# A change to a kernel

A Trainium2 kernel in raw Bass. Each change is traced through the code before it is run; then its result is given, and at the end why.

## The inputs

From the reference program:

~~~python
D_MODEL = 1024
BATCH = 1
SEQ = 256
DEPTH = 1
GRID_W = 64
CTX_LEN = 256
MIX_W = D_MODEL
GDN_W = MIX_W // 2
GDN_DK = 128
GDN_DV = 128
GDN_HEADS = GDN_W // GDN_DV
SSM_W = MIX_W - GDN_W
SSM_HEADDIM = 64
SSM_HEADS = SSM_W // SSM_HEADDIM
SSM_GROUPS = 2
SSM_STATE = 128
SHORT_CONV = 3
CHUNK = 64
D_FF = ((8 * D_MODEL // 3 + 127) // 128) * 128
FFN_CONV = 3
EPS = 1e-6
GDN_SPLITS = (GDN_HEADS * GDN_DK, GDN_HEADS * GDN_DK, GDN_HEADS * GDN_DV, GDN_W, 2 * GDN_HEADS, 2 * GDN_HEADS)
SSM_SPLITS = (SSM_W, SSM_W, SSM_GROUPS * SSM_STATE, SSM_GROUPS * SSM_STATE, 2 * SSM_HEADS)
IN_DIM = sum(GDN_SPLITS) + sum(SSM_SPLITS)
GDN_CONV_CH = 2 * GDN_HEADS * GDN_DK + GDN_HEADS * GDN_DV
SSM_CONV_CH = SSM_W + 2 * SSM_GROUPS * SSM_STATE
HEAD_DIM = 64
MIX_WIDTH = D_MODEL
A_HEADS = MIX_WIDTH // (2 * HEAD_DIM)
A_KV_HEADS = max(1, A_HEADS // 4)
B_HEADS = MIX_WIDTH // HEAD_DIM - A_HEADS
A_WIDTH = A_HEADS * HEAD_DIM
A_KV_WIDTH = A_KV_HEADS * HEAD_DIM
TOP_K = 2
def setup_inputs(seed=0):
    out = dict(first_inputs(seed))
    for name, value in second_inputs(seed + 1).items():
        if name != "x":
            out[name + "_2"] = value
    return out
def setup_inputs(seed=0):
    import zlib
    import numpy as np
    out = dict(_drawn_inputs(seed))
    spreads = {}
    factors = {'ffn_conv_b': 3.762,
     'q_norm_g_2': 3.066,
     'k_norm_g_2': 4.416,
     'out_norm_a_g_2': 11.465,
     'out_norm_b_g_2': 11.508,
     'router_group_b_2': 12.219,
     'router_expert_b_2': 22.27,
     'final_norm_g_2': 7.333,
     'norm2_g_2': 4.668}
    for name, (base, spread) in spreads.items():
        noise = np.random.default_rng([zlib.crc32(name.encode()), seed]).standard_normal(out[name].shape)
        drawn = base * np.exp(spread * noise) if base else spread * noise
        out[name] = jnp.asarray(drawn.astype(out[name].dtype))
    for name, factor in factors.items():
        out[name] = (out[name] * factor).astype(out[name].dtype)
    return out
~~~

## The kernel

This version passes the check below. Parts that the changes do not touch are left out, as marked.

~~~python
import math
from contextlib import ExitStack
import concourse.bass as bass
from concourse import mybir
P = 128
D = 1024
L = 256
T = L // P
KD = D // P
EPS = 1e-6
GH, SH, SG, SP_ = 4, 8, 2, 64
FF = 2816
# ... lines 13 to 21 stand in the diff
GRID = 64
WQ, WK, WV, WZG = 0, 512, 1024, 1536
WZS, WXS, WBC = 2064, 2576, 3088
ROWS = {}
_at = 0
for _name, _n in (("b_ada", 48), ("norm1", 8), ("norm2", 8), ("gconv", 36), ("sconv", 24), ("sconvb", 8),
                  ("mixg", 8), ("n1b", 8), ("outab", 8), ("n2b", 8), ("fconv", 9 * KF), ("fconvb", KF)):
# ... lines 29 to 31 left out
assert _at <= NROWS
RV = {}
_at = 0
for _name, _n in (("dtb", 24), ("alog", 24), ("ssmD", 8), ("qn", 64), ("kn", 64), ("rb", 36)):
# ... lines 36 to 38 left out
CO = {}
# ... lines 40 to 45 left out
def build(nc, ap, out):
    f32, i32 = mybir.dt.float32, mybir.dt.int32
    ACT, ALU, AX = mybir.ActivationFunctionType, mybir.AluOpType, mybir.AxisListType.X
    MUL, ADD, SUB = ALU.mult, ALU.add, ALU.subtract
    stack = ExitStack()
    with stack:
        sems = {}
        def S(name):
            if name not in sems:
                sems[name] = stack.enter_context(nc.semaphore(name))
            return sems[name]
        ring = stack.enter_context(nc.sbuf_tensor("ring", [P, 6 * 4096], f32))
        A = stack.enter_context(nc.sbuf_tensor("arena", [P, ARENA], f32))
        units = stack.enter_context(nc.sbuf_tensor("units", [P, NU + 2], i32))
        ps = [stack.enter_context(nc.psum_tensor(f"bank{i}", [P, 512], f32)) for i in range(8)]
        top = [0]
        def take(n, at=None):
# ... lines 63 to 68 left out
        C = lambda k, n: co[:, CO[k]:CO[k] + n]
        ident, ones = C("ident", P), C("ones", P)
# ... lines 71 to 74 left out
        V = lambda k, i, n=1: col[:, ROWS[k] + i:ROWS[k] + i + n]
        rowv = take(NRV)
        R = lambda k, n: rowv[:, RV[k]:RV[k] + n]
# ... lines 78 to 80 left out
        stat = take(32)
        rstd = take(32)
# ... lines 83 to 85 left out
        def lay(at, n):
            assert F0 + at + n <= ARENA, (at, n)
            return A[:, F0 + at:F0 + at + n]
        def tiles(v, t):
            return v.rearrange("p (t n) -> p t n", t=t)
# ... lines 91 to 128 left out
        xh, hT2 = tiles(lay(13824, 2048), 2), tiles(lay(15872, 2048), KD)
        fa, fs = [lay(17920 + L * i, L) for i in range(2)], [lay(18432 + L * i, L) for i in range(2)]
        junk = lay(18944, 1024)
        n2row = lay(19968, D)
# ... lines 133 to 141 left out
        prT = [lay(12288 + 512 * i, 512).rearrange("p (k t q) -> p k t q", k=2, t=2) for i in range(2)]
        bias = tiles(lay(13312, 512), 2)
        qkT = tiles(scratch(0, 26 * L), 26)
        uT = hT2
        u2, u2T = tiles(lay(0, 2048), 2), hT2
# ... lines 147 to 163 stand in the diff
                return 512, [g + 12 * a + 4 + i for a in range(3)], None, kT[:, i, :]
            if i < 8:
                return 512, [g + 12 * a + 4 + i for a in range(3)], None, csilu[i % 3]
            if i < 12:
                return 512, [s + 8 * a + i - 8 for a in range(3)], ROWS["sconvb"] + i - 8, csilu[i % 3]
            if i < 14:
                return 512, [s + 8 * a + i - 8 for a in range(3)], ROWS["sconvb"] + i - 8, BT[:, i - 12, :]
            if i < 16:
                return L, [s + 8 * a + i - 8 for a in range(3)], ROWS["sconvb"] + i - 8, CT[:, i - 14, :]
            return L, [g + 12 * a + i - 16 for a in range(3)], None, qT[:, i - 16, :]
# ... lines 174 to 196 left out
        def heads(v, n, e):
            return v.rearrange("p (h e) -> p h e", h=n, e=e)
        def wide(v, n):
            return v.unsqueeze(2).to_broadcast([P, v.shape[1], n])
        def each(v, h):
            return v.unsqueeze(1).to_broadcast([P, h, v.shape[1]])
        def rope(kind, t):
            at = CO["rope"] + (kind * T + t) * 2 * HD
# ... lines 205 to 242 left out
        def _(sp):
# ... lines 244 to 261 left out
                for s, (sem, n) in enumerate((("eg_ps", 1), ("eg_ps", 1), ("eu_ps", 1), ("eu_ps", 1),
                                              ("yn_ps", 2), ("yn_ps", 2))):
# ... lines 264 to 267 left out
            npairs = sp.value_load(units[0:1, NU:NU + 1], min_val=NPAIR, max_val=NU // 2)
# ... lines 269 to 276 left out
        def _(g):
# ... lines 278 to 281 left out
            g.dma_start(rowv, ap["rowv"].to_broadcast([P, NRV])).then_inc(S("in_rest"), 16)
# ... lines 283 to 292 left out
            def piece(u, d, kind):
                t = tile_of(u, d)
                if kind == "c":
                    n = 2 * (u - 2) + d + 1
                    g.wait_ge(S("ws_exp"), n)
                    mul(Ws[:, :, :], Ws[:, :, :], each(mask[d], 8)).then_inc(S("ws_mask"), 1)
                    if n > 1:
                        g.wait_ge(S("yd_ps"), n - 1)
                    mul(heads(xdt, 8, SP_), heads(xsN[:, t, :], 8, SP_),
                        wide(dtv[:, t, 12 * d + 4:12 * d + 12], SP_)).then_inc(S("xdt_ready"), 1)
                if kind == "e":
# ... lines 304 to 306 left out
                    mul(heads(xde, 8, SP_), heads(xsN[:, t, :], 8, SP_),
                        wide(dtkd[:, t, 12 * d + 4:12 * d + 12], SP_)).then_inc(S("xde_ready"), 1)
            def strip(u, d, l):
                mul(Mn[d][l % 2], NTu[u % 2][d], each(lvl[d][l], 4)).then_inc(S(f"mn{d}"), 1)
# ... lines 311 to 315 left out
            for u in range(4):
# ... lines 317 to 325 left out
                if u < 3:
# ... lines 327 to 335 left out
                    for d in range(2):
                        strip(u + 1, d, 1)
                        if u >= 1:
                            g.wait_ge(S("prep"), step(u + 1, d, "k"))
                            mul(PTu[(u + 1) % 2][d], PTu[(u + 1) % 2][d], each(mask[d], 4)).then_inc(S(f"pt{d}"), 1)
# ... lines 341 to 343 left out
            for i in range(16):
                mul(dg[i], ident, mod[:, (16 if i < 8 else 32) + i, 0:1].to_broadcast([P, P])).then_inc(S("dg"), 1)
            link_n = 0
            g.wait_ge(S("in2_ev"), 7)
            for t in range(1):
# ... lines 349 to 352 left out
                for a in range(2):
                    mul(r4[:, :, a, :], s4[:, :, 1 - a, :], each(sin[:, 32 * a:32 * a + 32], 16)) \
                        .then_inc(S("pool_rot"), 1)
                link_n += 2
                g.wait_ge(S("pool_rot"), link_n)
                mul(heads(src, 16, HD), heads(src, 16, HD), each(cos, 16)).then_inc(S("pool_rot"), 1)
# ... lines 359 to 370 stand in the diff
            a.dma_start(craw, ap["cc"]).then_inc(S("in_c"), 16)
            a.dma_start(x, ap["x"].rearrange("(t p) n -> p t n", p=P)).then_inc(S("in_x"), 16)
            a.dma_start(ctx, ap["ctx"].rearrange("(t p) n -> p t n", p=P)).then_inc(S("in_ctx"), 16)
            a.wait_ge(S("in_c"), 16)
            a.wait_ge(S("v_early"), 1)
            act(csil[:, :, 0:2], craw, ACT.Silu).then_inc(S("c_silu"), 1)
            def rows_copy(j):
# ... lines 378 to 380 left out
                act(arow[j % 2], ps[2 * (j % 2)][:, :], ACT.Copy).then_inc(S("rows_ev"), 1)
            def rms(k, srcs, space, ready=None):
                for i, s in enumerate(srcs):
                    if k == 0 and i in (0, 2):
                        a.wait_ge(S("in_ctx" if i else "in_x"), 16)
                    if k or i:
                        a.wait_ge(S("rms_sq"), (2 + 2 * k if k else 0) + i)
                    if ready:
                        a.wait_ge(S("x_step"), ready[i])
                    act(space, s, ACT.Square, accum_out=stat[:, i:i + 1]).then_inc(S("rms_sq"), 1)
                a.wait_ge(S("rms_mean"), k + 1)
                act(rstd[:, 0:len(srcs)], stat[:, 0:len(srcs)], ACT.Sqrt).then_inc(S("rms_root"), 1)
# ... lines 393 to 408 left out
            def k_rows(i):
                a.wait_ge(S("tr_ps"), 10 + i + 1)
                act(kN[:, :, i * P:(i + 1) * P], tiles(ps[6 + i % 2][:, :], 4), ACT.Copy).then_inc(S("kn_ev"), 1)
            for i in range(24):
# ... lines 413 to 417 left out
                if i < 20:
# ... lines 419 to 422 left out
                    act(cconv[i % 2][:, 0:n], b[:, 0:n], ACT.Identity, scale=col[:, taps[1]:taps[1] + 1],
                        bias=0.0 if wb is None else col[:, wb:wb + 1]).then_inc(S("conv_a"), 1)
# ... lines 425 to 433 left out
                if i in SQ_AT:
# ... lines 435 to 438 left out
                    act(root[n % 2], ps[3][:, :], ACT.Sqrt, scale=1.0 if n < 4 else float(P),
                        bias=C("eps", 4)[:, 0:1] if n < 4 else C("eps", 4)[:, 1:2]).then_inc(S("kq_root"), 1)
                if i == 21:
# ... lines 442 to 446 left out
                    act(gtmp[:, :, :], gtmp[:, :, :], ACT.Ln, bias=C("eps", 4)[:, 2:3]).then_inc(S("exp_done"), 1)
# ... lines 448 to 473 left out
            for t in range(T):
                a.wait_ge(S("y_gated"), t + 1)
                act((xdt, xde)[t], yacc[:, t, :], ACT.Square, accum_out=stat[:, 8 + t:9 + t]).then_inc(S("y_sq"), 1)
            for n, (c0, c1) in enumerate(((8, 10), (0, 8))):
                a.wait_ge(S("mean"), n + 1)
                act(rstd[:, c0:c1], stat[:, c0:c1], ACT.Sqrt).then_inc(S("root"), 1)
            def columns(nth, dest, scale, bias=None):
                for k in range(KD):
                    a.wait_ge(S("cols_ps"), nth * KD + k + 1)
                    act(dest[:, k, :], ps[2 + k % 2][:, 0:L], ACT.Identity, scale=scale(k),
                        bias=0.0 if bias is None else bias(k)).then_inc(S("cols_ev"), 1)
# ... lines 485 to 487 left out
            a.dma_start(fng1, ap["fng"].to_broadcast([P, D])).then_inc(S("in_rows"), 16)
            a.dma_start(fng2, ap["fng2"].to_broadcast([P, D])).then_inc(S("in_rows"), 16)
            a.dma_start(n2row, ap["n2row"].to_broadcast([P, D])).then_inc(S("in_rows"), 16)
            a.dma_start(bias, ap["bias"].rearrange("(t p) n -> p t n", p=P)).then_inc(S("in_rows"), 16)
# ... lines 492 to 496 left out
            for b in range(KF):
# ... lines 498 to 500 left out
                act(fa[b % 2], ps[b % 2][:, 0:L], ACT.Identity, scale=V("fconv", 4 * KF + b),
                    bias=V("fconvb", b)).then_inc(S("f_mid"), 1)
# ... lines 503 to 508 left out
            def qk_columns(i):
                a.wait_ge(S("qt_ps"), i + 1)
                act(qkT[0:HD, 2 * i:2 * i + 2, :], ps[i % 2][0:HD, :].rearrange("p (h t) -> p h t", h=2),
                    ACT.Copy).then_inc(S("qt_ev"), 1)
            for i, (c0, n) in enumerate(IN2):
                for t in range(T):
                    j = 2 * i + t
                    a.wait_ge(S("in2_ps"), j + 1)
                    act(pj[:, t, c0:c0 + n], ps[4 + j % 4][:, 0:n], ACT.Copy).then_inc(S("in2_ev"), 1)
                    if j == 4:
                        a.wait_ge(S("mean"), 3)
                        act(rstd[:, 0:20], stat[:, 0:20], ACT.Sqrt).then_inc(S("root"), 1)
# ... lines 521 to 525 left out
            def prob_rows(h):
                a.wait_ge(S("pt_ps"), h + 1)
                if h >= 2:
                    a.wait_ge(S("pv_ps"), h - 1)
                act(prT[h % 2], ps[2 + h % 2][:, :].rearrange("p (k t q) -> p k t q", k=2, t=2),
                    ACT.Copy).then_inc(S("pt_ev"), 1)
            for h in range(16):
                a.wait_ge(S("s_max"), h + 1)
                if h >= 2:
                    a.wait_ge(S("pt_ps"), h - 1)
                for t in range(T):
                    src = ps[h % 2][:, t * L:(t + 1) * L] if h < 8 else sc[h % 2][:, t, :]
                    act(pr[h % 2][:, t, :], src, ACT.Exp, scale=SCALE if h < 8 else 1.0,
                        bias=mx[:, h, t:t + 1], accum_out=sm[:, h, t:t + 1]).then_inc(S("s_exp"), 1)
# ... lines 540 to 542 left out
            prob_rows(15)
            a.wait_ge(S("pv_ps"), 16)
            for b in range(4):
                act(sqT[:, 512 * b:512 * b + 512], ps[4 + b][:, :], ACT.Square).then_inc(S("sqT"), 1)
# ... lines 547 to 566 stand in the diff
            pair(0)
            a.wait_ge(S("count_ready"), 1)
            npairs = a.value_load(units[0:1, NU:NU + 1], min_val=NPAIR, max_val=NU // 2)
            with a.Fori(1, npairs) as p:
                pair(p)
            rms(5, [x[:, 0, :], x[:, 1, :]], junk, (16, 18))
        @block.vector
        def _(v):
            tt, ts, stt = nc.vector.tensor_tensor, nc.vector.tensor_scalar, nc.vector.scalar_tensor_tensor
            n = [0]
            def link(ins):
                n[0] += 1
                ins.then_inc(S("dve"), 1)
                v.wait_ge(S("dve"), n[0])
            def rms(k, width=2):
                v.wait_ge(S("rms_sq"), 4 + 2 * k)
                ts(stat[:, 0:width], stat[:, 0:width], 1.0 / D, EPS, MUL, ADD).then_inc(S("rms_mean"), 1)
                v.wait_ge(S("rms_root"), k + 1)
                link(nc.vector.reciprocal(rstd[:, 0:width], rstd[:, 0:width]))
            nc.vector.memset(csil, 0.0).then_inc(S("v_early"), 1)
            rms(0, 4)
            for t in range(4):
                ts(xn[:, t, :], x[:, t, :] if t < 2 else ctx[:, t - 2, :], rstd[:, t:t + 1], None,
                   MUL).then_inc(S("xh"), 1)
            v.wait_ge(S("one_ps"), 1)
# ... lines 592 to 596 left out
            tt(scale1[:, :, :], scale1[:, :, :], wide(V("norm1", 0, 8), 2), MUL).then_inc(S("mod"), 1)
# ... lines 598 to 635 left out
            ts(beta[:, :, :], gx[:, :, 24:32], -1.0, None, MUL).then_inc(S("exp_arg"), 1)
# ... lines 637 to 642 left out
            tt(G[:, :, :], dtv[:, :, :], each(nega, 4), MUL).then_inc(S("v_early"), 1)
# ... lines 644 to 794 left out
            def residual(name, order, gain, before):
                for i, (bank, t, c) in enumerate(order):
                    v.wait_ge(S(name), before + i + 1)
                    xs = x[:, t, 512 * c:512 * c + 512]
                    if gain is None:
                        tt(xs, xs, ps[bank][:, :], ADD).then_inc(S("x_step"), 1)
                    else:
                        link(tt(tmpx[i % 2], ps[bank][:, :], gain[:, 512 * c:512 * c + 512], MUL))
                        tt(xs, xs, tmpx[i % 2], ADD).then_inc(S("x_step"), 1)
# ... lines 804 to 807 left out
            def ffn_hid(b):
                v.wait_ge(S("f_silu"), b + 1)
                v.wait_ge(S("up_ps"), b + 1)
                tt(hid[:, b, :], fs[b % 2], ps[2 + b % 2][:, 0:L], MUL).then_inc(S("f_hid"), 1)
# ... lines 812 to 832 left out
            v.wait_ge(S("x_step"), 8)
            v.wait_ge(S("in_rows"), 64)
            for t in range(T):
                stt(x[:, t, :], x[:, t, :], rstd[:, t:t + 1], fng1, MUL, MUL).then_inc(S("x_step"), 1)
            rms(3)
            v.wait_ge(S("x_step"), 10)
            for t in range(T):
                ts(xh[:, t, :], x[:, t, :], rstd[:, t:t + 1], None, MUL).then_inc(S("xh"), 1)
# ... lines 841 to 844 left out
            ts(stat[:, 0:20], stat[:, 0:20], 1.0 / HD, EPS, MUL, ADD).then_inc(S("mean"), 1)
# ... lines 846 to 869 left out
            v.wait_ge(S("in_rows"), 64)
            def over_sum(h):
                v.wait_ge(S("s_exp"), 2 * h + 2)
                link(nc.vector.reciprocal(sm[:, h, :], sm[:, h, :]))
                for t in range(T):
                    ins = ts(pr[h % 2][:, t, :], pr[h % 2][:, t, :], sm[:, h, t:t + 1], None, MUL)
                ins.then_inc(S("pr"), 1)
            for h in range(16):
                v.wait_ge(S("s_ps"), h + 1)
                if h < 8:
                    link(nc.vector.tensor_reduce(mx[:, h, :], tiles(ps[h % 2][:, :], 2), AX, ALU.max, negate=True))
                    ts(mx[:, h, :], mx[:, h, :], SCALE, None, MUL).then_inc(S("s_max"), 1)
                else:
                    v.wait_ge(S("s_exp"), 2 * h - 2)
                    link(stt(sc[h % 2], tiles(ps[h % 2][:, :], 2), SCALE, bias, MUL, ADD))
                    nc.vector.tensor_reduce(mx[:, h, :], sc[h % 2], AX, ALU.max, negate=True) \
                        .then_inc(S("s_max"), 1)
# ... lines 887 to 893 stand in the diff
                if k % 4 == 0:
                    half = tmpx[0][:, L * (k // 4):L * (k // 4) + L]
# ... lines 896 to 912 stand in the diff
                link(tt(e1, src, wide(top, w), ALU.is_equal))
# ... lines 914 to 1030 stand in the diff
                m[0] = 0
                v.wait_ge(S("sel"), p + 1)
                selection(lambda ins: chain(ins, p), 2 * p, True, "gsel")
                v.wait_ge(S("gsel"), p + 1)
                selection(lambda ins: chain(ins, p), 2 * p + 2, False, "sel")
                assert m[0] == LINKS
# ... lines 1037 to 1043 stand in the diff
            v.wait_ge(S("x_step"), 18)
            for t in range(T):
                stt(x[:, t, :], x[:, t, :], rstd[:, t:t + 1], fng2, MUL, MUL).then_inc(S("out_ready"), 1)
        @block.tensor
        def _(pe):
            mm, tr = nc.tensor.matmul, nc.tensor.transpose
            def rows(j, left, right):
                if j >= 2:
                    pe.wait_ge(S("rows_ev"), j - 1)
                for m in range(2):
                    for g in range(4):
                        ins = mm(ps[2 * (j % 2)][32 * g:32 * g + 32, :], left(2 * g + m), right(2 * g + m),
                                 start=(m == 0), stop=(m == 1), tile_position=(0, 32 * g))
                ins.then_inc(S("rows_ps"), 1)
            def fold(j, at, n):
                pe.wait_ge(S("rows_ev"), j + 1)
                for b in range(4):
                    ins = mm(ps[1][:, at + b * n:at + (b + 1) * n], arow[j % 2][:, b * P:(b + 1) * P],
# ... lines 1062 to 1088 left out
            ins.then_inc(S("one_ps"), 1)
            pe.wait_ge(S("xh"), 4)
# ... lines 1091 to 1229 left out
            def make(u, d, kind):
                t = tile_of(u, d)
                at = slice(t * P, (t + 1) * P)
# ... lines 1233 to 1257 left out
            for u in range(4):
# ... lines 1259 to 1286 left out
                for d in range(2):
                    t = tile_of(u, d)
                    at = slice(t * P, (t + 1) * P)
# ... lines 1290 to 1296 left out
                for d in range(2):
                    t = tile_of(u, d)
                    at = slice(t * P, (t + 1) * P)
# ... lines 1300 to 1308 left out
            def columns(nth, src):
                for k in range(KD):
                    if k >= 2:
                        pe.wait_ge(S("cols_ev"), nth * KD + k - 1)
                    for t in range(T):
                        ins = tr(ps[2 + k % 2][:, t * P:(t + 1) * P], src(k, t), ident)
                    ins.then_inc(S("cols_ps"), 1)
# ... lines 1316 to 1338 left out
            for b in range(KF):
                if b % 4 == 0:
                    wg = arrived(pe, ga_ch[b // 4])
                at = slice((b % 4) * P, (b % 4 + 1) * P)
# ... lines 1343 to 1375 left out
            pe.wait_ge(S("xh"), 8)
            columns(2, lambda k, t: xh[:, t, k * P:(k + 1) * P])
            pe.wait_ge(S("cols_ev"), 24)
# ... lines 1379 to 1406 left out
            def scores(h):
                qi, ki = (h, 8 + h // 4) if h < 8 else (2 + h, 10 + h)
                if h >= 2:
                    pe.wait_ge(S("s_exp"), 2 * (h - 1))
# ... lines 1411 to 1423 left out
            def values(h):
                vc = 640 + HD * (h // 4) if h < 8 else 1792 + HD * (h - 8)
                pe.wait_ge(S("pt_ev"), h + 1)
                e0, c0 = HD * (h % 2), L * (h // 2 % 2)
                for kt in range(2):
                    ins = mm(ps[4 + h // 4][e0:e0 + HD, c0:c0 + L], pj[:, kt, vc:vc + HD],
                             prT[h % 2][:, kt, :, :].rearrange("p t q -> p (t q)"), start=(kt == 0), stop=(kt == 1))
                ins.then_inc(S("pv_ps"), 1)
# ... lines 1432 to 1435 left out
                    prob_rows(h - 2)
                if h >= 3:
                    values(h - 3)
            for k in range(KD):
# ... lines 1440 to 1506 stand in the diff
                ins.then_inc(S("hidT_ps"), 1)
                gather(p + 2)
                pe.wait_ge(S("hidT_ev"), p + 1)
                product(p, 5, 4, hidT, 4, 0, "yn_ps")
                product(p, 4, 4, hidT, 4, 512, "yn_ps")
                pe.wait_ge(S("gsel"), p + 1)
                pe.wait_ge(S("xsel_a"), p + 2)
# ... lines 1514 to 1525 stand in the diff
    j, i = np.arange(P)[:, None], np.arange(P)[None, :]
    c[:, CO["ident"]:CO["ident"] + P] = i == j
    c[:, CO["ones"]:CO["ones"] + P] = 1
    c[:, CO["mf"]:CO["mf"] + P] = i >= j
    c[:, CO["mb"]:CO["mb"] + P] = i <= j
    c[:, CO["strict"]:CO["strict"] + P] = i > j
# ... lines 1532 to 1536 left out
    c[:, CO["iota"]:CO["iota"] + SLOT] = np.arange(SLOT)
    c[:, CO["desc"]:CO["desc"] + NE] = NE - np.arange(NE)
    c[:, CO["fold"]:CO["fold"] + 32] = j % 32 == i[:, 0:32]
# ... lines 1540 to 1544 left out
    row, colm = (tok // GRID).astype(np.float32), (tok % GRID).astype(np.float32)
    axial = np.concatenate([row[:, None] * inv(HD // 2), colm[:, None] * inv(HD // 2)], axis=1)
    linear = tok.astype(np.float32)[:, None] * inv(HD)
    for kind, ang in enumerate((axial, linear)):
        cos, sin = np.cos(ang.astype(np.float64)), np.sin(ang.astype(np.float64))
        tab = np.concatenate([cos, cos, -sin, sin], axis=1).astype(np.float32)
        for t in range(T):
            at = CO["rope"] + (kind * T + t) * 2 * HD
# ... lines 1553 to 1594 left out
    got = _run(nc, [{"in_" + n: a for n, a in arrays.items()}], core_ids=[0])
    return got.results[0]["out"].reshape(1, L, D)
~~~

## The check

Each version is built for the chip and then run in the instruction-level simulator with its race detector on. The run must end, and the outputs must be finite and agree with the reference within bounds. A version can fail by a data race, a semaphore race, a deadlock, NaN or inf, wrong values, a read of memory that it has not written, or a refusal by the build. The simulator fills memory that was never written with NaN and refuses most reads of bytes that still belong to an earlier tile.

## Change 1, to the kernel above

~~~diff
--- before.py
+++ after.py
@@ -13,9 +13,11 @@
 KF = FF // P
 ARENA = 28560
 NE, DE, SLOT = 32, 512, 64
-NPAIR = NE // 2
+NPAIR = 3
 EXTRA = 8
 NU = NE + EXTRA
+NUP = NU + 2
+FORCED = 5
 HD = 64
 SCALE = HD ** -0.5
 LEVELS = 7
@@ -147,17 +149,18 @@
         rw, lg = tiles(lay(2048, 288), KD), tiles(lay(2336, 72), 2)
         ra = [tiles(lay(2408 + 64 * i, 64), 2) for i in range(6)]
         rs = lay(2792, 32).rearrange("p (j t) -> p j t", t=2)
-        SL, GT = tiles(lay(2824, 2 * (NU + 2)), 2), tiles(lay(2912, 2 * (NU + 2)), 2)
+        SL, GT = tiles(lay(2824, 2 * NUP), 2), tiles(lay(2912, 2 * NUP), 2)
         cur = lay(3352, 8).rearrange("p (c t e) -> p c t e", c=2, t=2)
         sel, gsel = tiles(lay(3360, 256), 2), tiles(lay(3616, 256), 2)
         gselT = lay(4128, 256)
         xsel, hidN, sg, hidT = tiles(lay(4608, 1024), KD), lay(5632, 512), lay(6144, 512), tiles(lay(6656, 512), 4)
         yN = lay(7168, D)
-        over, scanA, scanB = (lay(8192 + 96 * i, 96) for i in range(3))
-        cnt = lay(8480, 40)
-        blk, unitE, unitB = tiles(lay(8520, 24), EXTRA), lay(8544, EXTRA), lay(8552, EXTRA)
-        place = lay(12288, EXTRA * 96)
-        ofexp, pick = tiles(lay(13056, EXTRA * NE), EXTRA), tiles(lay(8576, EXTRA * NE), EXTRA)
+        slotT, gateT = tiles(lay(8192, 256), 2), tiles(lay(8448, 256), 2)
+        onehot, entry, iota1 = lay(8704, NUP), lay(8752, 8), lay(8768, SLOT)
+        of_part, thr, forced = entry[:, 0:1], entry[:, 1:2], entry[:, 2:3]
+        taken, where = entry[:, 3:4], entry[:, 4:6]
+        rwn, lgT = tiles(lay(12288, 288), KD), lay(12576, L)
+        halves = lay(12832, 32)
         def item(i):
             g, s = ROWS["gconv"], ROWS["sconv"]
             if i < 4:
@@ -359,12 +362,6 @@
                 link_n += 1
                 g.wait_ge(S("pool_rot"), link_n)
                 nc.gpsimd.tensor_tensor(src, src, rotb[:, t, :], ADD).then_inc(S("rot_b0"), 1)
-            g.wait_ge(S("pv_ps"), 16)
-            g.wait_ge(S("s_exp"), 32)
-            g.wait_ge(S("s_max"), 16)
-            nc.gpsimd.memset(yN[:, 0:512], 0.0).then_inc(S("yn_a"), 1)
-            nc.gpsimd.memset(yN[:, 512:1024], 0.0).then_inc(S("yn_v"), 1)
-            nc.gpsimd.memset(gselT, 0.0).then_inc(S("gt_ev"), 1)
         @block.scalar
         def _(a):
             act = nc.scalar.activation
@@ -547,20 +544,34 @@
             a.wait_ge(S("mean"), 4)
             act(tmpx[0], tmpx[0], ACT.Sqrt).then_inc(S("root"), 1)
             a.dma_start(rw, ap["rw"].rearrange("(k p) n -> p k n", p=P)).then_inc(S("in_rw"), 16)
-            rms(4, [x[:, 0, :], x[:, 1, :]], junk, (13, 14))
-            columns(3, u2T, lambda k: V("n2b", k))
+            def router_square(t):
+                a.wait_ge(S("rms_sq"), 10 + t)
+                a.wait_ge(S("x_step"), 13 + t)
+                act(junk, x[:, t, :], ACT.Square, accum_out=stat[:, t:t + 1]).then_inc(S("rms_sq"), 1)
+            def router_column(k):
+                a.wait_ge(S("cols_ps"), 3 * KD + k + 1)
+                act(u2T[:, k, :], ps[4 + k % 4][:, 0:L], ACT.Copy).then_inc(S("cols_ev"), 1)
+            router_square(0)
+            router_column(0)
+            router_column(2)
+            router_column(4)
+            router_square(1)
+            router_column(6)
+            a.wait_ge(S("rms_mean"), 5)
+            act(rstd[:, 0:2], stat[:, 0:2], ACT.Sqrt).then_inc(S("rms_root"), 1)
             a.wait_ge(S("exp_arg"), 3)
             act(ra[0][:, :, 0:4], ra[0][:, :, 0:4], ACT.Exp)
             act(rs[:, 5, :], rs[:, 5, :], ACT.Exp).then_inc(S("exp_done"), 1)
-            a.wait_ge(S("gather_ps"), 1)
+            a.wait_ge(S("gather_a"), 1)
             act(xsel[:, 0:4, :], tiles(ps[6][:, :], 4), ACT.Copy).then_inc(S("xsel_a"), 1)
+            a.wait_ge(S("gather_b"), 1)
             act(xsel[:, 4:8, :], tiles(ps[7][:, :], 4), ACT.Copy).then_inc(S("xsel_v"), 1)
             def pair(p):
                 a.wait_ge(S("eg_ps"), p + 1)
                 act(sg, ps[5][:, :], ACT.Silu).then_inc(S("sg"), 1)
                 a.wait_ge(S("hidT_ps"), p + 1)
                 act(hidT, tiles(ps[5][:, :], 4), ACT.Copy).then_inc(S("hidT_ev"), 1)
-                a.wait_ge(S("gather_ps"), p + 2)
+                a.wait_ge(S("gather_a"), p + 2)
                 act(xsel[:, 0:4, :], tiles(ps[6][:, :], 4), ACT.Copy).then_inc(S("xsel_a"), 1)
                 a.wait_ge(S("yn_ps"), 2 * p + 1)
                 act(yN[:, 0:512], ps[5][:, :], ACT.Copy).then_inc(S("yn_a"), 1)
@@ -887,7 +898,7 @@
                 if h >= 1:
                     over_sum(h - 1)
             over_sum(15)
-            v.wait_ge(S("ss_ps"), 1)
+            v.wait_ge(S("one_ps"), 4)
             ts(tmpx[0], ps[0][:, :], 1.0 / 512, EPS, MUL, ADD).then_inc(S("mean"), 1)
             v.wait_ge(S("root"), 4)
             for k in range(KD):
@@ -896,17 +907,46 @@
                     link(nc.vector.reciprocal(half, half))
                 stt(uT[:, k, :], ps[4 + k // 2][:, L * (k % 2):L * (k % 2) + L], V("outab", k),
                     tmpx[0][:, L * (k // 4):L * (k // 4) + L], MUL, MUL).then_inc(S("o_norm"), 1)
-            residual("wo2_ps", [(2 * c + t, t, c) for c in range(2) for t in range(2)], None, 0)
+            desc, iota = C("desc", NE), C("iota", SLOT)
+            v.wait_ge(S("in_rw"), 16)
+            tt(rwn, rw, wide(V("n2b", 0, 8), 36), MUL).then_inc(S("router_v"), 1)
+            link(tt(ra[4][:, 0, 0:NE], C("fold", 32), iota[:, 0:NE], MUL))
+            link(nc.vector.tensor_reduce(of_part, ra[4][:, 0, 0:NE], AX, ADD))
+            link(nc.vector.tensor_reduce(taken, C("strict", P), AX, ADD))
+            link(ts(forced, taken, P - FORCED - 0.5, None, ALU.is_gt))
+            link(ts(thr, taken, -1.0, P - 1.0, MUL, ADD))
+            link(tt(thr, thr, of_part, SUB))
+            link(ts(thr, thr, SLOT / 32.0, None, MUL))
+            link(ts(iota1, iota, 1.0, None, ADD))
+            def wo2_add(c, t):
+                n = 2 * c + t
+                v.wait_ge(S("wo2_ps"), n + 1)
+                xs = x[:, t, 512 * c:512 * c + 512]
+                tt(xs, xs, ps[n][:, :], ADD).then_inc(S("x_step"), 1)
+            def regroup(c, t):
+                v.wait_ge(S("x_step"), 11 + 2 * c + t)
+                lanes = slice(64 * c, 64 * c + 64)
+                tt(u2[:, t, :].rearrange("q (k p) -> q p k", k=KD)[:, lanes, :],
+                   x[:, t, :].rearrange("q (p k) -> q p k", k=KD)[:, lanes, :],
+                   n2row.rearrange("q (p k) -> q p k", k=KD)[:, lanes, :], MUL).then_inc(S("u2"), 1)
+            def router_column(k):
+                v.wait_ge(S("cols_ps"), 3 * KD + k + 1)
+                nc.vector.tensor_copy(u2T[:, k, :], ps[4 + k % 4][:, 0:L]).then_inc(S("rc_v"), 1)
+            wo2_add(0, 0)
+            wo2_add(0, 1)
+            regroup(0, 0)
+            regroup(0, 1)
+            wo2_add(1, 0)
+            regroup(1, 0)
+            wo2_add(1, 1)
+            router_column(1)
+            router_column(3)
+            router_column(5)
+            regroup(1, 1)
+            router_column(7)
             rms(4)
-            v.wait_ge(S("x_step"), 14)
-            for t in range(T):
-                ts(xh[:, t, :], x[:, t, :], rstd[:, t:t + 1], None, MUL).then_inc(S("xh"), 1)
-            v.wait_ge(S("xh"), 10)
-            v.wait_ge(S("in_rows"), 64)
-            for t in range(T):
-                tt(u2[:, t, :].rearrange("q (k p) -> q p k", k=KD), xh[:, t, :].rearrange("q (p k) -> q p k", k=KD),
-                   n2row.rearrange("q (p k) -> q p k", k=KD), MUL).then_inc(S("u2"), 1)
-            desc, iota = C("desc", NE), C("iota", SLOT)
+            def each2(row):
+                return row.unsqueeze(1).to_broadcast([P, 2, row.shape[1]])
             def one_hot(dst, src, top, w):
                 e1 = ra[4][:, :, 0:w]
                 link(nc.vector.tensor_reduce(top, src, AX, ALU.max))
@@ -914,117 +954,93 @@
                 link(tt(e1, e1, each2(desc[:, 0:w]), MUL))
                 link(nc.vector.tensor_reduce(rs[:, 7, :], e1, AX, ALU.max))
                 link(tt(dst, e1, wide(rs[:, 7, :], w), ALU.is_equal))
-            def each2(row):
-                return row.unsqueeze(1).to_broadcast([P, 2, row.shape[1]])
-            v.wait_ge(S("one_ps"), 4)
-            link(tt(lg[:, :, :], tiles(ps[0][:, 0:72], 2), each2(R("rb", 36)), ADD))
+            v.wait_ge(S("router_ps"), 1)
+            nc.vector.tensor_copy(lgT[0:36, :], ps[0][0:36, 0:L]).then_inc(S("router_v"), 1)
+            v.wait_ge(S("router_ps"), 2)
+            for t in range(T):
+                link(stt(lg[:, t, :], ps[1][:, 36 * t:36 * t + 36], rstd[:, t:t + 1], R("rb", 36), MUL, ADD))
             gm, el, oh1, oh2 = ra[1][:, :, 0:4], ra[2], ra[3], ra[5]
             one_hot(gm, lg[:, :, 0:4], rs[:, 0, :], 4)
-            link(tt(ra[0][:, :, 0:4], lg[:, :, 0:4], wide(rs[:, 0, :], 4), SUB))
-            for t in range(T):
-                link(tt(heads(el[:, t, :], 4, 8), heads(lg[:, t, 4:36], 4, 8), wide(gm[:, t, :], 8), MUL))
             link(ts(gm, gm, -1.0, 1e30, ADD, MUL))
             for t in range(T):
-                link(tt(heads(el[:, t, :], 4, 8), heads(el[:, t, :], 4, 8), wide(gm[:, t, :], 8), ADD))
+                ins = tt(heads(el[:, t, :], 4, 8), heads(lg[:, t, 4:36], 4, 8), wide(gm[:, t, :], 8), ADD)
+            link(ins)
             one_hot(oh1, el, rs[:, 1, :], NE)
             link(stt(el.rearrange("p t n -> p (t n)"), oh1.rearrange("p t n -> p (t n)"), -3e38,
                      el.rearrange("p t n -> p (t n)"), MUL, ADD))
             one_hot(oh2, el, rs[:, 2, :], NE)
+            flag = ra[4]
+            tt(flag, oh1, oh2, ADD).then_inc(S("router_v"), 1)
+            tt(ra[0][:, :, 0:4], lg[:, :, 0:4], wide(rs[:, 0, :], 4), SUB)
             tt(rs[:, 5, :], rs[:, 2, :], rs[:, 1, :], SUB).then_inc(S("exp_arg"), 1)
+            v.wait_ge(S("router_v"), 3)
+            v.wait_ge(S("router_ps"), 3)
+            link(stt(el, tiles(ps[2][:, 0:64], 2), 1.0, flag, ADD, MUL))
+            def static_selection(at, name, gated):
+                for t in range(T):
+                    for e in range(2):
+                        ins = ts((gsel if gated else sel)[:, t, e * SLOT:(e + 1) * SLOT], iota1,
+                                 el[:, t, at + e:at + e + 1],
+                                 oh1[:, t, at + e:at + e + 1] if gated else rstd[:, t:t + 1], ALU.is_equal, MUL)
+                ins.then_inc(S(name), 1)
+            static_selection(0, "sel", False)
+            v.wait_ge(S("router_ps"), 4)
+            stt(taken, ps[3][:, 0:1], thr, forced, ALU.is_gt, ALU.max).then_inc(S("router_v"), 1)
             v.wait_ge(S("exp_done"), 4)
             link(nc.vector.tensor_reduce(rs[:, 3, :], ra[0][:, :, 0:4], AX, ADD))
             link(ts(rs[:, 4, :], rs[:, 5, :], 1.0, None, ADD))
             link(tt(rs[:, 3, :], rs[:, 3, :], rs[:, 4, :], MUL))
             link(nc.vector.reciprocal(rs[:, 3, :], rs[:, 3, :]))
             link(tt(rs[:, 4, :], rs[:, 3, :], rs[:, 5, :], MUL))
-            flag = ra[4]
-            tt(flag, oh1, oh2, ADD).then_inc(S("flag"), 1)
-            link(nc.vector.memset(SL[:, :, :], -1.0))
-            link(nc.vector.memset(GT[:, :, :], 0.0))
-            link(tt(oh1, oh1, wide(rs[:, 3, :], NE), MUL))
+            tt(oh1, oh1, wide(rs[:, 3, :], NE), MUL)
             link(tt(oh2, oh2, wide(rs[:, 4, :], NE), MUL))
-            v.wait_ge(S("flag"), 1)
-            v.wait_ge(S("one_ps"), 5)
-            link(ts(el, tiles(ps[1][:, 0:64], 2), 1.0, None, ADD))
-            link(tt(el, el, flag, MUL))
-            link(tt(oh1, oh1, oh2, ADD))
-            link(ts(SL[:, :, 0:NE], el, -1.0, None, ADD))
-            link(nc.vector.tensor_copy(GT[:, :, 0:NE], oh1))
-            def selection(chain, at, with_gate, name):
+            tt(oh1, oh1, oh2, ADD).then_inc(S("router_v"), 1)
+            v.wait_ge(S("router_v"), 5)
+            static_selection(0, "gsel", True)
+            v.wait_ge(S("gather_b"), 1)
+            static_selection(2, "sel", False)
+            v.wait_ge(S("router_ps"), 5)
+            link(nc.vector.tensor_copy(where, ps[3][:, 2:4]))
+            ts(onehot, iota[:, 0:NUP], where[:, 0:1], taken, ALU.is_equal, MUL)
+            ts(slotT, tiles(ps[1][:, 0:256], 2), thr, None, SUB)
+            nc.vector.tensor_copy(gateT, tiles(ps[1][:, 256:512], 2)).then_inc(S("router_v"), 1)
+            link(ts(halves[:, 0:20], iota[:, 0:40:2], where[:, 1:2], None, ALU.is_lt))
+            link(nc.vector.tensor_reduce(halves[:, 20:21], halves[:, 0:20], AX, ADD))
+            def selection(chain, at, gated, name):
                 chain(nc.vector.tensor_copy(cur[:, 0, :, :], SL[:, :, bass.ds(at, 2)]))
-                if with_gate:
+                if gated:
                     chain(nc.vector.tensor_copy(cur[:, 1, :, :], GT[:, :, bass.ds(at, 2)]))
                 for t in range(T):
                     for e in range(2):
-                        if with_gate:
-                            ins = ts(gsel[:, t, e * SLOT:(e + 1) * SLOT], iota, cur[:, 0, t, e:e + 1],
-                                     cur[:, 1, t, e:e + 1], ALU.is_equal, MUL)
-                        else:
-                            ins = ts(sel[:, t, e * SLOT:(e + 1) * SLOT], iota, cur[:, 0, t, e:e + 1], None,
-                                     ALU.is_equal)
+                        ins = ts((gsel if gated else sel)[:, t, e * SLOT:(e + 1) * SLOT], iota1, cur[:, 0, t, e:e + 1],
+                                 cur[:, 1, t, e:e + 1] if gated else rstd[:, t:t + 1], ALU.is_equal, MUL)
                 ins.then_inc(S(name), 1)
-            link(nc.vector.tensor_copy(cnt[:, 0:32], ps[1][:, 64:96]))
+            def unit_tables():
+                v.wait_ge(S("router_ps"), 6)
+                nc.vector.tensor_copy(SL[:, :, :], tiles(ps[2][:, 0:2 * NUP], 2))
+                nc.vector.tensor_copy(GT[:, :, :], tiles(ps[2][:, 2 * NUP:4 * NUP], 2))
+                nc.vector.tensor_copy(units[:, 0:NU], ps[2][:, 4 * NUP:4 * NUP + NU])
+                nc.vector.tensor_copy(units[:, NU:NU + 1], halves[:, 20:21]).then_inc(S("count_ready"), 1)
             LINKS = 3
             m = [0]
-            def chain(ins, p=0):
+            def chain(ins, p):
                 m[0] += 1
                 ins.then_inc(S("dve_loop"), 1)
-                v.wait_ge(S("dve_loop"), p * LINKS + m[0])
-            selection(link, 0, False, "sel")
-            v.wait_ge(S("sel"), 1)
-            selection(chain, 0, True, "gsel")
-            for r in range(3):
-                link(ts(over[:, NE * r:NE * r + NE], cnt[:, 0:32], float(SLOT * (r + 1)), None, ALU.is_gt))
-            link(nc.vector.tensor_reduce(cnt[:, 32:33], over, AX, ADD))
-            a_, b_ = over, scanA
-            for i in range(7):
-                w = 2 ** i
-                link(nc.vector.tensor_copy(b_[:, 0:w], a_[:, 0:w]))
-                link(tt(b_[:, w:96], a_[:, w:96], a_[:, 0:96 - w], ADD))
-                a_, b_ = b_, scanB if b_ is scanA else scanA
-            link(ts(a_, a_, float(NE - 1), None, ADD))
-            link(tt(a_, a_, over, MUL))
-            p3 = place.rearrange("p (u n) -> p u n", u=EXTRA)
-            link(tt(p3, each(a_, EXTRA), wide(iota[:, NE:NU], 96), ALU.is_equal))
-            p4 = place.rearrange("p (u b e) -> p u b e", u=EXTRA, b=3)
-            link(tt(ofexp, p4[:, :, 0, :], p4[:, :, 1, :], ADD))
-            link(tt(ofexp, ofexp, p4[:, :, 2, :], ADD))
-            link(nc.vector.tensor_reduce(blk.rearrange("p u b -> p (u b)"),
-                                         place.rearrange("p (n e) -> p n e", e=NE), AX, ADD))
-            link(ts(unitB, blk[:, :, 0], float(SLOT), None, MUL))
-            link(stt(unitB, blk[:, :, 1], 2.0 * SLOT, unitB, MUL, ADD))
-            link(stt(unitB, blk[:, :, 2], 3.0 * SLOT, unitB, MUL, ADD))
-            link(tt(pick, ofexp, each(iota[:, 0:NE], EXTRA), MUL))
-            link(nc.vector.tensor_reduce(unitE, pick, AX, ADD))
-            for t in range(T):
-                link(tt(pick, ofexp, each(el[:, t, :], EXTRA), MUL))
-                link(nc.vector.tensor_reduce(SL[:, t, NE:NU], pick, AX, ADD))
-                link(ts(SL[:, t, NE:NU], SL[:, t, NE:NU], -1.0, None, ADD))
-                link(tt(SL[:, t, NE:NU], SL[:, t, NE:NU], unitB, SUB))
-                link(tt(pick, ofexp, each(oh1[:, t, :], EXTRA), MUL))
-                link(nc.vector.tensor_reduce(GT[:, t, NE:NU], pick, AX, ADD))
-            link(nc.vector.tensor_copy(units[:, 0:NE], iota[:, 0:NE]))
-            link(nc.vector.tensor_copy(units[:, NE:NU], unitE))
-            for r in range(4):
-                link(ts(cnt[:, 33 + r:34 + r], cnt[:, 32:33], float(2 * r), None, ALU.is_gt))
-            link(nc.vector.tensor_reduce(cnt[:, 37:38], cnt[:, 33:37], AX, ADD))
-            ts(units[:, NU:NU + 1], cnt[:, 37:38], float(NPAIR), None, ADD).then_inc(S("count_ready"), 1)
-            def pair(p):
+                v.wait_ge(S("dve_loop"), p * LINKS + (m[0] - LINKS))
+            def pair(p, first_pair=False):
                 v.wait_ge(S("sg"), p + 1)
                 v.wait_ge(S("eu_ps"), p + 1)
                 tt(hidN.rearrange("s (k p) -> s p k", k=4), sg.rearrange("s (p k) -> s p k", k=4),
                    ps[4][:, :].rearrange("s (p k) -> s p k", k=4), MUL).then_inc(S("hid"), 1)
-                v.wait_ge(S("gather_ps"), p + 2)
+                if first_pair:
+                    unit_tables()
+                v.wait_ge(S("gather_b"), p + 2)
                 nc.vector.tensor_copy(xsel[:, 4:8, :], tiles(ps[7][:, :], 4)).then_inc(S("xsel_v"), 1)
                 v.wait_ge(S("yn_ps"), 2 * p + 2)
                 nc.vector.tensor_copy(yN[:, 512:1024], ps[4][:, :]).then_inc(S("yn_v"), 1)
                 v.wait_ge(S("gt_ps"), p + 1)
                 nc.vector.tensor_copy(gselT, ps[6][:, 0:256]).then_inc(S("gt_ev"), 1)
-            v.wait_ge(S("gsel"), 1)
-            v.wait_ge(S("gather_ps"), 1)
-            selection(chain, 2, False, "sel")
-            assert m[0] == LINKS
-            pair(0)
+            pair(0, True)
             v.wait_ge(S("count_ready"), 1)
             npairs = v.value_load(units[0:1, NU:NU + 1], min_val=NPAIR, max_val=NU // 2)
             with v.Fori(1, npairs) as p:
@@ -1037,7 +1053,7 @@
                 pair(p)
             for t in range(T):
                 for c in range(2):
-                    v.wait_ge(S("sc_ps"), 2 * t + c + 1)
+                    v.wait_ge(S("router_ps"), 6 + 2 * t + c + 1)
                     xs = x[:, t, 512 * c:512 * c + 512]
                     tt(xs, xs, ps[2 * t + c][:, :], ADD).then_inc(S("x_step"), 1)
             rms(5)
@@ -1440,67 +1456,118 @@
                 pe.wait_ge(S("sqT"), k // 2 + 1)
                 ins = mm(ps[0][:, L * (k // 4):L * (k // 4) + L], ones, sqT[:, L * k:L * k + L], start=(k % 4 == 0),
                          stop=(k % 4 == 3))
-            ins.then_inc(S("ss_ps"), 1)
+            ins.then_inc(S("one_ps"), 1)
             for c in range(2):
                 w = arrived(pe, wo2_ch[c])
                 for t in range(T):
                     token_rows(2 * c + t, w, uT, t, 512, "wo2_ps", c == t == 0)
-            pe.wait_ge(S("xh"), 10)
-            columns(3, lambda k, t: xh[:, t, k * P:(k + 1) * P])
-            pe.wait_ge(S("cols_ev"), 32)
-            pe.wait_ge(S("in_rw"), 16)
-            for t in range(T):
-                for k in range(KD):
-                    ins = mm(ps[0][:, t * 36:(t + 1) * 36], u2T[:, k, t * P:(t + 1) * P], rw[:, k, :],
-                             start=(k == 0), stop=(k == KD - 1))
-            ins.then_inc(S("one_ps"), 1)
-            pe.wait_ge(S("flag"), 1)
+            def router_column_read(k):
+                if k % 2:
+                    pe.wait_ge(S("rc_v"), k // 2 + 1)
+                else:
+                    pe.wait_ge(S("cols_ev"), 3 * KD + k // 2 + 1)
+            def router_column(k):
+                if k == 0:
+                    pe.wait_ge(S("x_step"), 12)
+                    pe.wait_ge(S("o_norm"), KD)
+                if k == 4:
+                    pe.wait_ge(S("x_step"), 14)
+                if k >= 4:
+                    router_column_read(k - 4)
+                for t in range(T):
+                    ins = tr(ps[4 + k % 4][:, t * P:(t + 1) * P], x[:, t, k * P:(k + 1) * P], ident)
+                ins.then_inc(S("cols_ps"), 1)
+            def router_logits(k):
+                router_column_read(k)
+                if k == 0:
+                    pe.wait_ge(S("router_v"), 1)
+                ins = mm(ps[0][0:36, 0:L], rwn[:, k, :], u2T[:, k, :], start=(k == 0), stop=(k == KD - 1))
+                if k == KD - 1:
+                    ins.then_inc(S("router_ps"), 1)
+            for k in range(KD + 2):
+                if k < KD:
+                    router_column(k)
+                if k >= 2:
+                    router_logits(k - 2)
+            pe.wait_ge(S("router_v"), 2)
+            for t in range(T):
+                ins = tr(ps[1][:, 36 * t:36 * t + 36], lgT[0:36, t * P:(t + 1) * P], ident[0:36, 0:36])
+            ins.then_inc(S("router_ps"), 1)
             flag = ra[4]
-            mm(ps[1][:, 0:NE], C("strict", P), flag[:, 0, :], start=True, stop=True)
-            mm(ps[1][:, NE:2 * NE], ones, flag[:, 0, :], start=True, stop=False)
-            mm(ps[1][:, NE:2 * NE], C("strict", P), flag[:, 1, :], start=False, stop=True)
-            mm(ps[1][:, 2 * NE:3 * NE], ones, flag[:, 0, :], start=True, stop=False)
-            mm(ps[1][:, 2 * NE:3 * NE], ones, flag[:, 1, :], start=False, stop=True).then_inc(S("one_ps"), 1)
+            def by_entry(v):
+                return v.unsqueeze(1).to_broadcast([P, 4, NE])
+            pe.wait_ge(S("router_v"), 3)
+            mm(ps[2][:, 0:NE], C("strict", P), flag[:, 0, :], start=True, stop=True)
+            mm(ps[2][:, NE:2 * NE], ones, flag[:, 0, :], start=True, stop=False)
+            mm(ps[2][:, NE:2 * NE], C("strict", P), flag[:, 1, :], start=False, stop=True).then_inc(S("router_ps"), 1)
+            for t in range(T):
+                ins = mm(ps[3][:, 0:1], by_entry(flag[:, t, :]), ones[:, 0:1], start=(t == 0), stop=(t == T - 1))
+            ins.then_inc(S("router_ps"), 1)
             def gather(n):
                 pe.wait_ge(S("sel"), n)
                 for k in range(KD):
                     for t in range(T):
                         ins = mm(ps[6 + k // 4][:, (k % 4) * P:(k % 4 + 1) * P], u2[:, t, k * P:(k + 1) * P],
                                  sel[:, t, :], start=(t == 0), stop=(t == 1))
-                ins.then_inc(S("gather_ps"), 1)
+                    if k == 3:
+                        ins.then_inc(S("gather_a"), 1)
+                ins.then_inc(S("gather_b"), 1)
+            def entries():
+                pe.wait_ge(S("router_v"), 4)
+                mm(ps[3][:, 2:3], C("strict", P), taken, start=True, stop=True)
+                mm(ps[3][:, 3:4], ones, taken, start=True, stop=True)
+                pe.wait_ge(S("router_v"), 5)
+                for i, table in enumerate((ra[2], ra[3])):
+                    for t in range(T):
+                        ins = mm(ps[1][:, (2 * i + t) * P:(2 * i + t + 1) * P], by_entry(table[:, t, :]), ident,
+                                 start=True, stop=True)
+                ins.then_inc(S("router_ps"), 1)
+            def by_unit():
+                pe.wait_ge(S("router_v"), 6)
+                for i, table in enumerate((slotT, gateT)):
+                    for t in range(T):
+                        mm(ps[2][:, (2 * i + t) * NUP:(2 * i + t + 1) * NUP], table[:, t, :], onehot,
+                           start=True, stop=True)
+                mm(ps[2][:, 4 * NUP:5 * NUP], of_part.to_broadcast([P, P]), onehot, start=True, stop=True) \
+                    .then_inc(S("router_ps"), 1)
             def product(p, bank, s, left, nk, c0, name):
                 for j in range(2):
                     if c0 == 0:
                         pe.wait_ge(S(f"loaded{s + j}"), p * 16 + 16 * (base[s + j] + 1))
                 w = [slot(s + j).rearrange("p (k n) -> p k n", k=nk) for j in range(2)]
                 for k in range(nk):
+                    if name == "eg_ps" and k == 4:
+                        pe.wait_ge(S("xsel_v"), p + 1)
                     for j in range(2):
                         ins = mm(ps[bank][j * SLOT:(j + 1) * SLOT, :], left[:, k, j * SLOT:(j + 1) * SLOT],
                                  w[j][:, k, c0:c0 + 512], start=(k == 0), stop=(k == nk - 1))
                 ins.then_inc(S(name), 1)
-            def scatter(p, last):
-                pe.wait_ge(S("yn_a"), p + 1)
-                pe.wait_ge(S("yn_v"), p + 1)
-                pe.wait_ge(S("gt_ev"), p + 1)
+            def scatter(p, opens, last):
+                pe.wait_ge(S("yn_a"), p)
+                pe.wait_ge(S("yn_v"), p)
+                pe.wait_ge(S("gt_ev"), p)
                 for t in range(T):
                     for c in range(2):
                         ins = mm(ps[2 * t + c][:, :], gselT[:, t * P:(t + 1) * P], yN[:, 512 * c:512 * c + 512],
-                                 start=False, stop=last)
+                                 start=opens, stop=last)
                         if last:
-                            ins.then_inc(S("sc_ps"), 1)
+                            ins.then_inc(S("router_ps"), 1)
+            pe.wait_ge(S("u2"), 4)
             gather(1)
-            pe.wait_ge(S("yn_a"), 1)
-            for t in range(T):
-                for c in range(2):
-                    mm(ps[2 * t + c][:, :], yN[:, 0:P], u2[:, 0, 0:512], start=True, stop=False)
-            def pair(p):
+            def pair(p, nth=2):
                 pe.wait_ge(S("xsel_a"), p + 1)
-                pe.wait_ge(S("xsel_v"), p + 1)
-                pe.wait_ge(S("yn_a"), p + 1)
+                if nth:
+                    pe.wait_ge(S("yn_a"), p)
                 product(p, 5, 0, xsel, KD, 0, "eg_ps")
-                pe.wait_ge(S("yn_v"), p + 1)
+                if nth == 0:
+                    entries()
+                else:
+                    pe.wait_ge(S("yn_v"), p)
                 product(p, 4, 2, xsel, KD, 0, "eu_ps")
-                scatter(p, False)
+                if nth == 0:
+                    by_unit()
+                else:
+                    scatter(p, nth == 1, False)
                 pe.wait_ge(S("hid"), p + 1)
                 for f in range(4):
                     ins = tr(ps[5][:, f * P:(f + 1) * P], hidN[:, f * P:(f + 1) * P], ident)
@@ -1514,12 +1581,13 @@
                 for t in range(T):
                     ins = tr(ps[6][:, t * P:(t + 1) * P], gsel[:, t, :], ident)
                 ins.then_inc(S("gt_ps"), 1)
-            pair(0)
+            pair(0, 0)
             pe.wait_ge(S("count_ready"), 1)
             npairs = pe.value_load(units[0:1, NU:NU + 1], min_val=NPAIR, max_val=NU // 2)
-            with pe.Fori(1, npairs) as p:
+            pair(1, 1)
+            with pe.Fori(2, npairs) as p:
                 pair(p)
-            scatter(npairs, True)
+            scatter(npairs, False, True)
 def constants():
     import numpy as np
     c = np.zeros((P, NCO), np.float32)
~~~

### Trace

1. The hunks, in order.
- Constants: NPAIR 16→3, NUP = 42, FORCED = 5.
- Layout: new slotT, gateT, onehot, entry, iota1, rwn, lgT, halves; over, scan, place and pick are gone.
- Pool: three memsets with `yn_a`, `yn_v`, `gt_ev` increments removed.
- Scalar: split squares, even router columns, `gather_ps` split into `gather_a`/`gather_b`.
- Vector: `one_ps` 4 replaces `ss_ps`; residual, regroup and odd columns are interleaved; routing, tables, `dve_loop` formula and final waits on `router_ps` are new.
- Tensor: raw-x router columns, transposed logits, ranks in bank 2, counts in bank 3, `entries`, `by_unit`, scatter opening at pair 1, `Fori(2, npairs)`.

2. Layout. SL 2824..2908, GT 2912..2996, slotT 8192..8448, gateT ..8704, onehot 8704..8746, entry 8752..8760, iota1 8768..8832. The new tiles do not overlap each other or yN (ending at 8192). rwn, lgT and halves take 12288..12864, inside prT. Could rwn overwrite a live prT? Vector first waits `one_ps` 4, set by the sum matmuls; these wait `sqT`, which scalar raises after `pv_ps` 16. All prT reads are over.

3. Early vector constants. The row sum of `strict` is 127-j. `forced` is 127-j > 122.5, so entries 0..4. thr = j - j%32, times 2, giving 64·(j//32). Each step is linked. These are correct for four blocks of 32 experts.

4. Residual and `x_step`. It enters at 10; adds (0,0), (0,1), (1,0), (1,1) make 11..14. Columns 0..3 read x[:, t, 0:512] after 12; columns 4..7 after 14. Regroup(c,t) waits 11+2c+t; its lanes 0..63 of (p k) cover features 0..511, exactly half c. Square 0 waits 13, square 1 waits 14. All fit.

5. u2T aliases uT. Could router column 0 overwrite uT while wo2 products read it? The scalar write waits `cols_ps` 25, whose transpose comes after all four wo2 products on TensorE. The Trainium skill (TensorE page) states that matmuls complete in program order. Closed.

6. Router banks. Column k uses bank 4+k%4. Column 4 reuses bank 4 after `cols_ev` 25; column 5 after `rc_v` 1; column 6 after `cols_ev` 26; column 7 after `rc_v` 2. The first use also waits `o_norm` 8. Logits in bank 0 start after `x_step` 12, past the bank-0 add. Bank 1 transposes come later still, and banks 2 and 3 were read by adds 13 and 14, which column 4 waited for.

7. Is there a circular wait among the columns? Scalar runs square 0, columns 0, 2, 4, square 1, column 6. Vector finishes all adds before columns 1, 3, 5, then regroup and column 7. TensorE column 4 needs x_step 14 and scalar column 0; logits 2 needs scalar column 2; column 5 needs vector column 1. Every need precedes its consumer. `rms_sq` goes 10, 11, 12 and vector rms(4) waits 12; `rms_mean` and `rms_root` reach 5.

8. Mathematics of normalization. Logits are rw·n2b against raw x, then `stt` multiplies by rstd and adds the bias. `sel` carries rstd, so gathering u2 = x·n2row yields normalized rows. lgT is [36,256] and each transpose gives [128,36]. Same function.

9. `router_v` is raised by vector only: rwn 1, lgT 2, flag 3, taken 4, oh1 5, gateT 6. `router_ps` is raised by TensorE only: logits 1, transpose 2, ranks 3, counts 4, entries 5, by_unit 6, final scatter 7..10. The residual waits 6+2t+c+1 = 7..10. Consistent.

10. Same-engine reads. The unlinked `tt(oh1,…rs3)` is followed by a linked `tt(oh2,…)`; the sum raises `router_v` and 5 is awaited before gsel. flag is awaited at 3. taken is read in onehot after the wait for 5. `where` is linked before onehot and halves. The group mask leaves el finite. Closed.

11. Entry tables. The broadcast stationary [P,4,32] gives 128 entries. Counts compare with 0, 64, 128, 192. Entry positions come from strict; entries 0..4 are always taken, so units 0..3 are experts 0..3, matching both static selections. The total is at least 5 and halves counts ceil(total/2) ≥ 3. With 512 assignments, about 39 natural entries at most, plus forced empty ones that themselves add no natural entry, stay within 40. SL, made from el minus thr, is 1..64 for a matching slot, against iota1; an empty unit is all zero and matches nothing. The last prefetch at 40:42 fits 42 columns.

12. Do bank starts clear an open sum? Banks 1, 2 and 3 hold closed groups when a new start is issued. Scatter opens banks 0..3 once, at pair 1. TensorE has waited `count_ready` 1 by then, after vector read bank 2, and banks 1 and 3 were read before `router_v` 6. The PSUM page's warning on first_mm is met.

13. First pair. gather(1) waits u2 4 and sel 1. `eg` reads xsel 0..3 after `xsel_a` 1 and waits `xsel_v` 1 at k = 4, before either gather(2) or `eu`. entries waits router_v 5; vector reaches it without needing entries. sel is rewritten after `gather_b` 1. Vector's unit_tables comes after hid and waits router_ps 6, raised before TensorE waits hid. No cycle.

14. Removed memsets. Scatter(p) now waits yn_a, yn_v and gt_ev at p, equal to completed pairs: 1 at pair 1, npairs at the end. gather(p+2) rewrites bank 6 after gt_ev p, and bank 7 after xsel_v p+1. The mixed `xsel_v` increments are ordered: the second needs gather_b 2, which follows the wait for 1.

15. Loop chain. `dve_loop` starts at 0 at p = 1; the waits are 3p-3+m: 1, 2, 3, then 4, 5, 6 at p = 2. sel 2 and gsel 1 stand before p = 1. gsel p+1 precedes rewriting cur. The offsets fit.

16. The weight-loading loop on sync is left out; the printed piece lists a semaphore and count per slot and then reads the count with minimum 3. Nothing printed contradicts experts 0..3 for two static pairs.

17. Operands: PSUM is read by vector and scalar only, one PSUM tensor per instruction; widths are at most 512. A PSUM fp32 copy into int32 units converts small integers exactly.

18. No fault is found. The riskiest new access is the opening scatter into banks 0..3 that held routing tables; TensorE's wait on `count_ready` 1 before `pair(1, 1)` closes it. The forecast is a pass, with a remainder for unprinted loading lines and rounding in routing.

Verdict before the run: it passes the check (chance of passing: 82 in 100).

### Result

The version was refused by the build.

~~~text
AssertionError: matmul: the stationary operand (lhsT) lowers to [[28560, 128], [0, 4], [1, 32]], which must be a [K, M] pattern with exactly one free dimension (got 3 dims including the partition dim); slice or rearrange lhsT so its free dims merge (the compiler back end: "RHS AP can only have one free dimension")
  line 1662, in kernel: build(nc, ap, out)
  line 1063, in build: @block.tensor
  line 1504, in _: ins = mm(ps[3][:, 0:1], by_entry(flag[:, t, :]), ones[:, 0:1], start=(t == 0), stop=(t == T - 1))
~~~

## Trying a fix

The message says that the stationary operand of the count product into `ps[3][:, 0:1]` has two free dimensions, `[0, 4]` and `[1, 32]`, where only one is allowed. Added helper `by_entry` brings this about: it repeats a `[P, NE]` slice four times with step 0, and that repeat cannot merge with the unit step of 32 experts. `entries()` has the same slip for `ra[2]` and `ra[3]` with `ident`. A repair must supply the 128 output rows as four copies of 32 without a repeated stationary pattern. `rows` already does this: it writes `32 * g:32 * g + 32` of one bank with `tile_position=(0, 32 * g)`. Four plain 32-column products per table need no new SBUF tile, no copy and no extra semaphore, unlike materialised repeats.

~~~diff
--- before.py
+++ after.py
@@ -1495,12 +1495,12 @@
             ins.then_inc(S("router_ps"), 1)
             flag = ra[4]
-            def by_entry(v):
-                return v.unsqueeze(1).to_broadcast([P, 4, NE])
             pe.wait_ge(S("router_v"), 3)
             mm(ps[2][:, 0:NE], C("strict", P), flag[:, 0, :], start=True, stop=True)
             mm(ps[2][:, NE:2 * NE], ones, flag[:, 0, :], start=True, stop=False)
             mm(ps[2][:, NE:2 * NE], C("strict", P), flag[:, 1, :], start=False, stop=True).then_inc(S("router_ps"), 1)
-            for t in range(T):
-                ins = mm(ps[3][:, 0:1], by_entry(flag[:, t, :]), ones[:, 0:1], start=(t == 0), stop=(t == T - 1))
+            for q in range(4):
+                for t in range(T):
+                    ins = mm(ps[3][32 * q:32 * q + 32, 0:1], flag[:, t, :], ones[:, 0:1],
+                             start=(t == 0), stop=(t == T - 1), tile_position=(0, 32 * q))
             ins.then_inc(S("router_ps"), 1)
             def gather(n):
@@ -1520,6 +1520,7 @@
                 for i, table in enumerate((ra[2], ra[3])):
                     for t in range(T):
-                        ins = mm(ps[1][:, (2 * i + t) * P:(2 * i + t + 1) * P], by_entry(table[:, t, :]), ident,
-                                 start=True, stop=True)
+                        for q in range(4):
+                            ins = mm(ps[1][32 * q:32 * q + 32, (2 * i + t) * P:(2 * i + t + 1) * P],
+                                     table[:, t, :], ident, start=True, stop=True, tile_position=(0, 32 * q))
                 ins.then_inc(S("router_ps"), 1)
             def by_unit():
~~~

Each stationary slice is now `[128, 32]` with one free dimension, and quadrant q receives the rows that repeat q held. The count sum over t opens and closes within its own quadrant, and the last product still raises `router_ps` once. The semaphore totals stay the same. What remains is a fault that the refusal hid, such as the step-0 `of_part.to_broadcast([P, P])` stationary, which has one free dimension, or an error in the routing values. Chance of passing: 77 in 100.

The patched version failed with a data race.

~~~text
RaceCondition: Single-core race (core 0)
WRITE(arena) without proper synchronization with prior op READ(arena) which is DVE instruction #707, but this WRITE is only synchronized with DVE instructions through #703.
Prior Instruction I-2733 : DVE TensorScalarPtr out=[dt.float32@arena_set+24088:[[28560, 128], [1, 256]]] in=[dt.float32@bank7_set+256:[[512, 128], [1, 256]], dt.float32@arena_set+3231:[[28560, 128], [1, 1]], dt.float32@arena_set+18968:[[28560, 128], [1, 256]]] op0=AluOpType.mult reverse0=False op1=AluOpType.mult reverse1=False apply_transpose=False is_tensor_scalar_addr=False is_scalar_tensor_tensor=True is_tensor_tensor_scan=False negate_second_output=False  update:S[o_norm]++1
[cut]
~~~

### A second try, on top of the first

The first try's fault is gone: the build passes, and a race that the refusal hid now shows. The message is cut after the prior instruction, DVE #707. It reads bank 7 at 256 and writes 24088, so it is the `o_norm` product for k = 7. Its third input, 18968 to 19224, is the second half of `tmpx[0]`. Output `uT[:, 7, :]` lies at offset 17664, so F0 is 6424 and that half starts at offset 12544. The new `rwn` takes 12288 to 12576 and overlaps it. The last `link` before is the second reciprocal, #703; k = 4 to 7 follow unwaited. The likely offender is therefore the added `tt(rwn, ...)`. Step 2 checked only prT. Vector must wait for `o_norm` to reach KD before that write; this also covers `lgT`.

~~~diff
--- before.py
+++ after.py
@@ -910,4 +910,5 @@
             desc, iota = C("desc", NE), C("iota", SLOT)
             v.wait_ge(S("in_rw"), 16)
+            v.wait_ge(S("o_norm"), KD)
             tt(rwn, rw, wide(V("n2b", 0, 8), 36), MUL).then_inc(S("router_v"), 1)
             link(tt(ra[4][:, 0, 0:NE], C("fold", 32), iota[:, 0:NE], MUL))
~~~

The wait counts all eight `o_norm` increments, so every read of `tmpx[0]` has ended before `rwn` or `lgT` is written. TensorE waits for the same total, and Vector has already issued all eight products, so no deadlock follows. No space or count changes. The remaining risk is another reuse race or wrong routing values beyond this point, because the simulator stopped here. Chance of passing: 76 in 100.

The patched version passed the check.

The run confirms both repairs under the simulator; the patched version was not run on a chip. Together they cure the faults. The race message is cut before it names the writer, and the line that places `tmpx[0]` is left out. That `rwn` is the writer follows from the offsets and from the instruction order, and the pass agrees with it, although the added wait also covers every later write by Vector. Neither hunk on the 32-row products was tested alone. Try 1's "Four plain 32-column products per table" is four per table and per `t`, so eight per table.

## Why change 1 failed

These two free dimensions merge only if the outer step equals the inner step times its count, here 1 times 32. The step of 0 does not meet that here, so the repeat stays a second free dimension; the build's assertion gives the limit of one. Before the change the printed left operands of the rank products were plain slices such as `C("strict", P)`.

The second rule concerns reused bytes: a compute instruction's write over them needs a wait or an explicit drain that covers the last read by a compute instruction, on Vector itself too, because the race detector does not take program order between two Vector instructions as synchronization. `tmpx[0]` is read last by the products that raise `o_norm`. Before the change the next printed Vector work was `residual("wo2_ps", ...)`, which writes `x`, not those bytes. The old `place` also began at 12288, but it was written only after many linked Vector instructions. The change put `rwn` over `tmpx[0]` and wrote it directly after the products, with only `in_rw` awaited.

On a chip. The build refuses this version, so no program exists and nothing reaches a chip.

The trace in hindsight. Step 11 missed the first fault: "The broadcast stationary [P,4,32] gives 128 entries." The count of 128 is right, but the step took the view as a usable stationary operand without writing down its steps. Step 17 was the operand check, but it covered PSUM access, widths of at most 512 and the conversion to int32, and passed over the left operands of the new matmuls. The printed operands `gselT[:, t * P:(t + 1) * P]` and `rwn[:, k, :]` each have one free dimension, and so has `of_part.to_broadcast([P, P])`, which the patched version keeps.

Step 2 missed the second fault. It asked whether `rwn` could overwrite a live `prT` and closed the question with `one_ps` 4, but other tiles share those offsets. `tmpx[0]` is written after that very wait, so the wait cannot cover its readers. Step 6 named `o_norm` 8 only for the PSUM banks. Step 18's "No fault is found" and its forecast of a pass rest on these omissions. The `router_ps`, `router_v` and `dve_loop` counts of steps 9 and 15 recount correctly.

To carry over. When a change feeds a broadcast or rearranged view to a matmul as its stationary operand, write the view as step and count pairs and check that its free dimensions merge into one. A step of 0 over a repeated run of 32 does not merge. When a new tile takes old bytes, list every tile that shares them and find a wait that covers the last read of each, reads by the same engine included.
